# A change to a kernel

A Trainium2 kernel in raw Bass. Each change is traced through the code before it is run; then its result is given, and at the end why.

## The inputs

From the reference program:

~~~python
D_MODEL = 1024
BATCH = 1
SEQ = 2048
DEPTH = 1
DEC_BATCH = 1
DEC_SEQ = 256
PAST_LEN = 128
D_MIX = D_MODEL
D_HYENA = D_MIX // 2
HYENA_GROUPS = 8
HYENA_ORDER = 2
SHORT_CONV = 3
FILTER_BANDS = 16
FILTER_EMB = 1 + 2 * FILTER_BANDS
FILTER_HIDDEN = 64
N_DIR = 2
DECAY_MIN = -math.log(1e-2) / 1.5
DECAY_MAX = -math.log(1e-2) / 0.3
DECAY_SHIFT = 0.05
N_HEADS = 8
QK_NOPE = 64
QK_ROPE = 32
QK_HEAD = QK_NOPE + QK_ROPE
V_HEAD = 64
D_ATTN = N_HEADS * V_HEAD
Q_LORA = 256
KV_LORA = 128
ROPE_THETA = 10000.0
Q_BLOCK = 128
N_EXPERTS = 16
EC_CAPACITY = 2
D_EXPERT = 512
EPS = 1e-6
COL_HYENA = (HYENA_ORDER + 1) * D_HYENA
COL_Q = COL_HYENA + Q_LORA
COL_KV = COL_Q + KV_LORA
D_IN = COL_KV + QK_ROPE
kernel_name = "hymba_hyena_mla_ec_encoder"
~~~

The reference program's inputs, by name, type and shape:

~~~text
x_prompt: float32 [1, 2048, 1024]
x_sample: float32 [1, 256, 1024]
attn_norm: float32 [1, 1024]
w_in: float32 [1, 1024, 1952]
conv_w: float32 [1, 3, 1536]
conv_b: float32 [1, 1536]
filt_w1: float32 [1, 33, 64]
filt_b1: float32 [1, 64]
filt_w2: float32 [1, 64, 64]
filt_b2: float32 [1, 64]
filt_w3: float32 [1, 64, 2048]
filt_freq: float32 [1, 64]
filt_decay: float32 [1, 2, 2, 512]
hyena_bias: float32 [1, 2, 512]
q_a_norm: float32 [1, 256]
w_uq: float32 [1, 256, 768]
kv_a_norm: float32 [1, 128]
w_ukv: float32 [1, 128, 1024]
q_norm: float32 [1, 96]
k_norm: float32 [1, 96]
out_norm: float32 [1, 1024]
w_out: float32 [1, 1024, 1024]
mlp_norm: float32 [1, 1024]
w_router: float32 [1, 1024, 16]
w_gate: float32 [1, 16, 1024, 512]
w_up: float32 [1, 16, 1024, 512]
w_down: float32 [1, 16, 512, 1024]
~~~

## The kernel

This version passes the check below. Parts that the changes do not touch are left out, as marked.

~~~python
import math
from contextlib import ExitStack
import numpy as np
import concourse.bass as bass
from concourse import mybir
F32, F16, BF16 = mybir.dt.float32, mybir.dt.float16, mybir.dt.bfloat16
I32, U32 = mybir.dt.int32, mybir.dt.uint32
ALU = mybir.AluOpType
ACT = mybir.ActivationFunctionType
AX = mybir.AxisListType
P = 128
D = 1024
KD = D // P
GROUPS = (2048, 256)
T = sum(GROUPS)
NT = T // P
NTP = GROUPS[0] // P
DH = 512
CH = 3 * DH
QL, KVL, RD = 256, 128, 32
CM = QL + KVL + RD
NH, ND, QH, VH = 8, 64, 96, 64
E_N, FE = 16, 512
FEAT, FH = 33, 64
# ... lines 25 to 91 left out
    half = w * np.exp(-1j * np.pi * b / N1)
# ... lines 93 to 173 left out
    def sem(name):
        TAKEN.append(nc.alloc_semaphore(prefix + name))
        return TAKEN[-1]
# ... lines 177 to 188 left out
def copy_rows(eng, tile, ap, i, sem, store=False):
    g = int(i >= NTP)
    here = tile_rows(ap, i)
    n = 1 if g else P // (GROUPS[0] // N2)
    for m in range(n):
        part, whole = (tile, here) if g else (tile[m * P // n:(m + 1) * P // n, :], here[m])
        eng.dma_start(*((whole, part) if store else (part, whole))).then_inc(sem, 16)
# ... lines 196 to 198 left out
MOST = 2.0 ** 15
def project(nc, io):
    W = T // 2
    FCH = [(c, min(c + 512, W)) for c in range(0, W, 512)]
    NCH = CH // P
# ... lines 204 to 210 left out
    XB = 3
    T1 = [L // N2 for L in GROUPS]
    F_STEPS = 6 + len(FCH)
    C_PARTS = 4
    KP = KD // C_PARTS
    with ExitStack() as ctx:
        def sb(name, shape, dt=F32):
            return ctx.enter_context(nc.sbuf_tensor("pj_" + name, shape, dt))
        sem = semaphores(nc, ctx, "pj_")
        xT, xL = sb("xT", [P, KD, T], F16), sb("xL", [P, KD, T], F16)
        wch = sb("wch", [P, KD, P])
        wH, wL = ([sb(f"w{n}{b}", [P, KD, P], F16) for b in range(2)] for n in "HL")
        small = sb("small", [P, 2 * C_PARTS + 2 * NCH + 11])
        w_sum = {"c": small[:, 0:C_PARTS], "u": small[:, C_PARTS:C_PARTS + NCH]}
        w_each = {g: small[:, at:at + n] for g, at, n in (("c", C_PARTS + NCH, C_PARTS), ("u", 2 * C_PARTS + NCH, NCH))}
        singles = [small[:, at:at + 1] for at in range(2 * C_PARTS + 2 * NCH, 2 * C_PARTS + 2 * NCH + 11)]
        w_size, w_scale, w_both, w_back = ({g: singles[2 * n + m] for m, g in enumerate("cu")} for n in range(4))
        x_size, x_scale, tiny = singles[8:]
        taps, cbias = sb("taps", [P, 3, NCH]), sb("cbias", [P, NCH])
        c = sb("c", [P, NT, CM])
        eye = sb("eye", [P, P])
        wq, wkv = sb("wq", [P, 2, NH * QH]), sb("wkv", [P, NH * (ND + VH)])
        rope = sb("rope", [P, NT, 2 * RD])
        qan, kvan = sb("qan", [P, 2]), sb("kvan", [P, 1])
        gain, backs = sb("gain", [P, 2, QH]), sb("backs", [P, 2, QH])
        size, size_in = sb("size", [P, 2, 2]), sb("size_in", [P, 2])
# ... lines 237 to 246 left out
        R1 = sb("R1", [P, 66 * (T1[0] + T1[1]) + T + NT * P])
        R2 = sb("R2", [P, 10752])
        def view(region, at, shape):
            n = math.prod(shape[1:])
            flat = region[0:shape[0], at:at + n]
            if len(shape) == 2:
                return flat
            names = "abcd"[:len(shape) - 1]
            return flat.rearrange(f"p ({' '.join(names)}) -> p {' '.join(names)}",
                                  **{a: m for a, m in zip(names, shape[1:])})
        feats, arg, turns, h1, h2 = (view(R1, n * W, [2 * FEAT if n == 0 else P, W]) for n in range(5))
        uP, uS = view(R1, 0, [P, 66 * T1[0]]), view(R1, 66 * T1[0], [P, 66 * T1[1]])
        zc = view(R1, 66 * (T1[0] + T1[1]), [P, T])
# ... lines 260 to 265 stand in the diff
        wc = c[:, NT - KD:, :]
        c_flat = c[:, :, :].rearrange("p t f -> p (t f)")
        w_out = [c_flat[:, b * D:(b + 1) * D] for b in range(2)]
        out_junk = c_flat[:, 2 * D:2 * D + D // 2].bitcast(BF16)
# ... lines 270 to 273 left out
        qk = [view(R2, b * H2 * QH, [P, H2, QH]) for b in range(2)]
        sq = view(R2, 2 * H2 * QH, [P, H2, QH])
        ra, rb = (view(R2, 3 * H2 * QH + b * H2 * RD, [P, H2, RD]) for b in range(2))
        v = [view(R2, 5632 + b * NH * VH, [P, NH, VH]) for b in range(2)]
        parts = [R2[:, 6656 + b * H2 * P:6656 + (b + 1) * H2 * P].bitcast(F16).rearrange("p (s h d) -> p s h d", s=2, h=H2)
                 for b in range(2)]
        ps = ctx.enter_context(nc.psum_tensor("pj_ps", [P, 8, 512], F32))
        pX = [ps[:, 2 * b:2 * b + 2, :].rearrange("p b (k t) -> p (b k) t", t=P) for b in range(2)]
        pC = ps[:, 4, 0:CM]
# ... lines 283 to 286 left out
        pT = ps[:, 7, 0:3 * P]
        pN = ps[:, 7, 3 * P:3 * P + 1]
        pW = {"c": ps[:, 7, 3 * P + 8:3 * P + 8 + C_PARTS], "u": ps[:, 7, 3 * P + 16:3 * P + 16 + NCH]}
        consts, cleared = sem("consts"), sem("cleared")
# ... lines 291 to 296 stand in the diff
        x_sized, cH_made, cL_made, wH_made, wL_made = (
            sem("x_sized"), sem("cH_made"), sem("cL_made"), sem("wH_made"), sem("wL_made"))
        f_made, f_chain, sines, h_stored = sem("f_made"), sem("f_chain"), sem("sines"), sem("h_stored")
        squared, with_eps, have_rstd, normed = sem("squared"), sem("with_eps"), sem("have_rstd"), sem("normed")
        x_turned, x_first, x_second = sem("x_turned"), sem("x_first"), sem("x_second")
        c_made, c_moved, c_squared, with_eps_c, have_rc = (
            sem("c_made"), sem("c_moved"), sem("c_squared"), sem("with_eps_c"), sem("have_rc"))
        scaled, sized, sized_out = sem("scaled"), sem("sized"), sem("sized_out")
        v_squared, v_summed, v_sized, v_scaled = sem("v_squared"), sem("v_summed"), sem("v_sized"), sem("v_scaled")
        w_of_v = wkv[:, :].rearrange("p (h d) -> p h d", h=NH)[:, :, ND:]
# ... lines 307 to 311 left out
        rope_moved, heads_sq, summed = sem("rope_moved"), sem("heads_sq"), sem("summed")
        with_eps2, have_rh, chain, roped = sem("with_eps2"), sem("have_rh"), sem("chain"), sem("roped")
        padded, high_made, low_made = sem("padded"), sem("high_made"), sem("low_made")
        out_done = [sem(f"out_done{b}") for b in range(2)]
# ... lines 316 to 324 stand in the diff
            return q % 2 if q >= SLOTS - NB else 0
        @block.sync
        def _(sp):
            copy_rows(sp, x[0], x_rows(0), 0, x_in[0])
            sp.dma_start(gainx, io["attn_norm"].to_broadcast([P, D])).then_inc(gain_in, 16)
            sp.dma_start(eye[:, :], io["tab_eye"]).then_inc(gain_in, 16)
            for i in range(C_PARTS):
                sp.dma_start(part_of(wc, i), io["w_in"][0, i * KP * P:(i + 1) * KP * P, CH:].rearrange("(k p) f -> p k f", p=P)
                             ).then_inc(wc_in[i], 16)
            copy_rows(sp, x[1], x_rows(1), 1, x_in[1])
            copy_rows(sp, x[2], x_rows(2), 2, x_in[2])
            sp.wait_ge(cleared, 2)
            for half in range(2):
                f, h = slice(half * FEAT, (half + 1) * FEAT), slice(half * FH, (half + 1) * FH)
                for dst, src in ((feats[f, :], io["tab_feats"][:, half * W:(half + 1) * W]), (w1[f, h], io["filt_w1"][0]),
# ... lines 340 to 367 stand in the diff
                if n + 1 < NCH:
                    sp.wait_ge(wL_made, n + 1)
                    load_chunk(sp, n + 1)
                if n == OUT_FROM:
# ... lines 372 to 379 left out
                if n == OUT_FROM + KD // 2 + 1:
                    sp.wait_ge(out_squared, KD)
                    sp.dma_start(io["WS"], out_sum).then_inc(sized_out, 16)
# ... lines 383 to 386 left out
                if 1 <= n <= NCH:
# ... lines 388 to 390 left out
            sp.wait_ge(sized_out, 48)
            sp.wait_ge(h_stored, 32)
            for g in range(2):
                sp.wait_ge(z_out[g], 16 * NCH)
        @block.gpsimd
        def _(pool):
# ... lines 397 to 433 left out
            def low_heads(m):
                pool.wait_ge(high_made, m + 1)
                pool.tensor_tensor(parts[m % 2][:, 1, :, 0:QH], qk[m % 2], parts[m % 2][:, 0, :, 0:QH], ALU.subtract
                                   ).then_inc(low_made, 1)
            for t in range(NT):
# ... lines 439 to 452 stand in the diff
                root_heads(m)
                low_heads(m)
        @block.scalar
        def _(act):
            def square_x(t):
                act.wait_ge(x_in[t % XB], 16 * row_copies(t, XB))
                if t:
                    act.wait_ge(squared, t)
                act.activation(sqx, x[t % XB], ACT.Square, scale=D ** -0.5, accum_out=ms[:, t:t + 1]).then_inc(squared, 1)
            def copy_xT(t):
                act.wait_ge(x_turned, t + 1)
                if t == 0:
# ... lines 465 to 475 stand in the diff
                act.activation(junk[:, :], c[:, t, 0:QL], ACT.Square, scale=QL ** -0.5,
                               accum_out=msc[:, t, 0:1]).then_inc(c_squared, 1)
                act.wait_ge(c_squared, 2 * t + 1)
                act.activation(junk[:, 0:KVL], c[:, t, QL:QL + KVL], ACT.Square, scale=KVL ** -0.5,
                               accum_out=msc[:, t, 1:2]).then_inc(c_squared, 1)
            def sine(n):
                act.wait_ge(f_chain, F_STEPS * (n + 1))
                act.activation((h1, h2)[n], arg, ACT.Sin).then_inc(sines, 1)
            def move_size(g):
# ... lines 485 to 502 stand in the diff
                           accum_out=x_size[:, 0:1]).then_inc(x_sized, 1)
            for i in range(C_PARTS):
                act.wait_ge(wc_in[i], 16)
# ... lines 506 to 532 stand in the diff
                at, (t0, width) = n % NB, BLOCKS[n % NB]
                src, back = pU[n % 2], w_back["u"][:, 0:1]
                act.wait_ge(u_done, n + 1)
                if n == 0:
                    act.wait_ge(w_backed["u"], 1)
                if n >= NB:
                    act.wait_ge(conv, 9 * (n // NB) - (3 if at < 4 else 0))
                if at < 4:
                    last = act.activation(uP[:, T1[0] + t0:T1[0] + t0 + width], src, ACT.Copy, scale=back)
                    if t0 == 0:
                        last = act.activation(uP[:, 65 * T1[0]:66 * T1[0] - 1], src[:, 1:T1[0]], ACT.Copy, scale=back)
                    if at == 0:
                        last = act.activation(uP[:, 1:T1[0]], src[:, width - T1[0]:width - 1], ACT.Copy, scale=back)
                else:
                    act.activation(uS[:, T1[1]:T1[1] + width], src[:, 0:width], ACT.Copy, scale=back)
                    act.activation(uS[:, 65 * T1[1]:66 * T1[1] - 1], src[:, 1:T1[1]], ACT.Copy, scale=back)
                    last = act.activation(uS[:, 1:T1[1]], src[:, width - T1[1]:width - 1], ACT.Copy, scale=back)
                last.then_inc(u_moved, 1)
            def move_z(q):
# ... lines 552 to 557 left out
                act.activation(zst[:, tiles, :], pZ[z_bank(q)][:, 0:width].rearrange("p (i c) -> p i c", c=P), ACT.Copy
                               ).then_inc(z_moved, 1)
            def copy_cT(m):
# ... lines 561 to 563 left out
                act.activation(cT[m % 2][:, :, :], pT.rearrange("p (k t) -> p k t", k=3), ACT.Copy).then_inc(cT_ready, 1)
# ... lines 565 to 570 left out
            def move_k(m):
# ... lines 572 to 576 left out
                act.activation(v[m % 2], of_k[:, :, ND:], ACT.Copy).then_inc(k_moved, 1)
            def square_heads(m):
# ... lines 579 to 583 left out
                act.activation(sq, qk[m % 2], ACT.Square, scale=QH ** -0.5).then_inc(heads_sq, 1)
            def high_heads(m):
# ... lines 586 to 590 left out
                act.activation(parts[m % 2][:, 0, :, 0:QH], qk[m % 2], ACT.Copy).then_inc(high_made, 1)
# ... lines 592 to 633 left out
        def _(pe):
            def turn_x(t):
                pe.wait_ge(normed, t + 1)
# ... lines 637 to 641 left out
            def make_c(t):
                pe.wait_ge(x_second, 2 * t + 2)
                if t:
                    pe.wait_ge(c_moved, t)
                for k in range(KD):
                    if t == 0 and k % KP == 0:
                        pe.wait_ge(cL_made, k // KP + 1)
                    for x, w in ((xT, wcH), (xT, wcL), (xL, wcH)):
                        last = pe.matmul(pC, x[:, k, rows(t)], w[:, k, :], start=(k == 0 and x is xT and w is wcH),
                                         stop=(k == KD - 1 and x is xL))
                last.then_inc(c_made, 1)
            def add_squares(g, n):
                pe.wait_ge(w_squared[g], n)
                pe.matmul(pW[g], ones[:, :], w_sum[g][:, :], start=True, stop=True).then_inc(w_summed[g], 1)
            def hidden(n):
                if n:
                    pe.wait_ge(sines, n)
                else:
                    pe.wait_ge(f_in, 16 * 12)
                for m, (c0, c1) in enumerate(FCH):
                    last = pe.matmul(pF[:, m, 0:c1 - c0], (w1, w2)[n][:, :], (feats, h1)[n][:, c0:c1], start=True, stop=True)
                last.then_inc(f_made, 1)
            pe.wait_ge(gain_in, 32)
            turn_x(0)
            pe.wait_ge(consts, 4)
            add_squares("c", C_PARTS)
            turn_x(1)
            for t in range(NT):
# ... lines 670 to 680 stand in the diff
                ch, (t0, width) = n // NB, BLOCKS[n % NB]
                if n % NB == 0:
                    pe.wait_ge(wL_made, ch + 1)
                if n >= 2:
                    pe.wait_ge(u_moved, n - 1)
                for k in range(KD):
                    for w, x in ((wH, xT), (wH, xL), (wL, xT)):
                        last = pe.matmul(pU[n % 2][:, 0:width], w[ch % 2][:, k, :], x[:, k, t0:t0 + width],
                                         start=(k == 0 and w is wH and x is xT), stop=(k == KD - 1 and w is wL))
# ... lines 690 to 722 left out
            pe.wait_ge(c_moved, NT)
            pe.wait_ge(f_chain, F_STEPS + len(FCH))
# ... lines 725 to 739 left out
        def _(dve):
            dve.memset(w1, 0.0).then_inc(cleared, 1)
            dve.memset(w2, 0.0).then_inc(cleared, 1)
            def norm(t):
# ... lines 744 to 748 left out
                dve.scalar_tensor_tensor(xn[t % 2], x[t % XB], rstd[:, t:t + 1], gainx, ALU.mult, ALU.mult).then_inc(normed, 1)
# ... lines 750 to 754 left out
            def angles(n):
                dve.wait_ge(f_made, n + 1)
                if n:
                    dve.wait_ge(sines, n)
                for m, (c0, c1) in enumerate(FCH):
                    dve.tensor_scalar(arg[:, c0:c1], pF[:, m, 0:c1 - c0], (b1, b2)[n][:, 0:1], fr[:, 0:1], ALU.add, ALU.mult
                                      ).then_inc(f_chain, 1)
                at = F_STEPS * n + len(FCH)
                dve.wait_ge(f_chain, at)
# ... lines 764 to 769 stand in the diff
                    dve.wait_ge(f_chain, at + m)
                    dve.scalar_tensor_tensor(arg, turns, -part, arg, ALU.mult, ALU.add).then_inc(f_chain, 1)
# ... lines 772 to 778 stand in the diff
            def size_gains():
                dve.tensor_scalar(backs[:, :, :], gain[:, :, :], -1.0, None, ALU.mult).then_inc(sized, 1)
                dve.tensor_reduce(size[:, 0, :], gain[:, :, :], AX.X, ALU.max).then_inc(sized, 1)
                dve.wait_ge(sized, 2)
                dve.tensor_reduce(size[:, 1, :], backs[:, :, :], AX.X, ALU.max).then_inc(sized, 1)
                dve.wait_ge(sized, 3)
                dve.scalar_tensor_tensor(size_in[:, :], size[:, 0, :], 1e-18, size[:, 1, :], ALU.max, ALU.max).then_inc(sized, 1)
                dve.wait_ge(sized, 4)
                dve.reciprocal(size[:, 0, :], size_in[:, :]).then_inc(sized, 1)
                dve.wait_ge(sized, 5)
                for g in range(2):
                    dve.tensor_scalar(gain[:, g, :], gain[:, g, :], size[:, 0, g:g + 1], None, ALU.mult).then_inc(scaled, 1)
                dve.scalar_tensor_tensor(size_in[:, 0:1], size_in[:, 0:1], QH ** -0.5, size_in[:, 1:2], ALU.mult, ALU.mult
                                         ).then_inc(sized, 1)
# ... lines 793 to 799 left out
            def find_back(g):
# ... lines 801 to 803 left out
                dve.reciprocal(w_back[g][:, :], w_both[g][:, :]).then_inc(w_backed[g], 1)
            def split_chunk(n):
                dve.wait_ge(wH_made, n + 1)
                dve.scalar_tensor_tensor(wL[n % 2][:, :, :], wch[:, :, :], w_scale["u"][:, 0:1], wH[n % 2][:, :, :],
# ... lines 808 to 810 left out
            norm(1)
            find_back("c")
            for i in range(C_PARTS):
                dve.wait_ge(cH_made, i + 1)
# ... lines 815 to 839 stand in the diff
                dve.memset(edge[:, 66 * T1[g] - 1:66 * T1[g]], 0.0).then_inc(edges, 1)
            dve.wait_ge(c_squared, 2 * NT)
            for b in range(2):
                dve.memset(parts[b][:, :, :, QH:], 0.0).then_inc(padded, 1)
            dve.wait_ge(padded, 2)
            for b in range(2):
                last = dve.memset(parts[b][:, 0, NH:, QH:QH + 1], MAX_UNIT)
# ... lines 847 to 867 left out
            def share_rope(m):
# ... lines 869 to 872 left out
                dve.tensor_copy(qk[m % 2][:, NH:, ND:], c[:, m, QL + KVL:].unsqueeze(1).to_broadcast([P, NH, RD])
# ... lines 874 to 881 left out
            def norm_heads(m):
# ... lines 883 to 885 left out
                for g in range(2):
                    part = xh[:, NH * g:NH * g + NH, :]
                    dve.wait_ge(have_rh, 2 * m + g + 1)
                    dve.tensor_tensor(part, part, rh[:, NH * g:NH * g + NH].unsqueeze(2).to_broadcast([P, NH, QH]), ALU.mult
                                      ).then_inc(chain, 1)
                    dve.wait_ge(chain, 7 * m + 2 * g + 1)
# ... lines 892 to 897 stand in the diff
                dve.tensor_tensor(rb[:, :, 0:half], turn[:, :, half:], nsin, ALU.mult).then_inc(chain, 1)
                dve.tensor_tensor(rb[:, :, half:], turn[:, :, 0:half], sin, ALU.mult).then_inc(chain, 1)
                dve.wait_ge(chain, 7 * m + 7)
                dve.tensor_tensor(turn, ra, rb, ALU.add).then_inc(roped, 1)
            dve.wait_ge(scaled, 6)
            norm_c(0)
            for n in range(SLOTS + 1):
# ... lines 905 to 912 left out
                if n % NB == 2 and n // NB + 1 < NCH:
# ... lines 914 to 933 left out
def load_filters(sp, io, ahead, order, landed):
    for d in range(2):
        at = (2 * d + order) * DH
        sp.dma_start(ahead["w3"][d * FH:(d + 1) * FH, :], io["filt_w3"][0, :, at:at + DH]).then_inc(landed, 16)
        sp.dma_start(ahead["decay"][:, d, :], io["filt_decay"][0, d, order:order + 1, :].to_broadcast([P, DH])).then_inc(landed, 16)
# ... lines 939 to 941 left out
def load_bias(sp, io, ahead, order, landed):
    sp.dma_start(ahead["bias"][:, :], io["hyena_bias"][0, order:order + 1, :].to_broadcast([P, DH])).then_inc(landed, 16)
# ... lines 944 to 948 left out
def attend(nc, io, z, ahead):
# ... lines 950 to 972 left out
    with ExitStack() as ctx:
# ... lines 974 to 977 left out
        sem = semaphores(nc, ctx, "at_")
# ... lines 979 to 984 left out
        scale = sb("scale", [P, 1])
# ... lines 986 to 1040 left out
        def rest(eng, g, half):
            r = g % RING
            eng.wait_ge(p_made, g + 1)
            eng.tensor_tensor(p2[r][:, half, :], pf[:, r, half, :], p1[r][:, half, :], ALU.subtract).then_inc(
                own_done if own(g, half) else others_done, 1)
        @block.sync
        def _(sp):
# ... lines 1048 to 1070 left out
            def put_max(h, b, qb):
                sp.wait_ge(max_moved, NQ * h + qb + 1)
                sp.dma_start(qT[b][QH:QH + 1, 0, qb * QB:(qb + 1) * QB], nmx[:, :]).then_inc(max_in, 16)
# ... lines 1074 to 1147 left out
        def _(act):
            act.dma_start(eye[:, :], io["tab_eye"]).then_inc(eye_in, 16)
            act.dma_start(v[:, :, :], io["V"][0:L, 0, :].rearrange("(k p) d -> p k d", p=P)).then_inc(v_in, 16)
            act.dma_start(scale[:, :], io["S"]).then_inc(consts, 16)
# ... lines 1152 to 1351 left out
             "hidden": sb("hidden", [2 * FH, T]),
# ... lines 1353 to 1365 left out
def first_stage(nc, io, s, order):
# ... lines 1367 to 1370 left out
    with ExitStack() as ctx:
# ... lines 1372 to 1375 left out
        sem = semaphores(nc, ctx, f"fs{order}_")
# ... lines 1377 to 1392 left out
        dft_in, h_made, tapped, sized, summed, mixed = (
            sem("dft_in"), sem("h_made"), sem("tapped"), sem("sized"), sem("summed"), sem("mixed"))
        last_in, topped, normed, inverted = (
            sem("last_in"), sem("topped"), sem("normed"), sem("inverted"))
# ... lines 1397 to 1402 left out
        def _(sp):
            def load_hidden(tokens, sem):
                for d in range(2):
                    sp.dma_start(s["hidden"][d * FH:(d + 1) * FH, tokens], io["H"][:, tokens]).then_inc(sem, 16)
# ... lines 1407 to 1465 left out
        def _(act):
# ... lines 1467 to 1470 left out
            def after(i):
# ... lines 1472 to 1475 left out
                act.activation(size[:, 0, :], s["z"][:, i, 0:DH], ACT.Square, scale=Z_BOUND / MOST,
                               accum_out=s["sizes"][:, i:i + 1]).then_inc(z_squared, 1)
                act.wait_ge(z_squared, i + 1)
                act.wait_ge(tapped, i + 1)
                act.activation(size[:, :, :], tap[:, i % TAPS, :, :], ACT.Abs).then_inc(sized, 1)
            def lag(i):
                b = i % 2
                if closes:
# ... lines 1484 to 1486 left out
                    act.activation(a[:, b, 0, :], pZ[:, 0, :], ACT.Copy).then_inc(z_moved, 1)
                if i >= 2:
                    act.wait_ge(a_out[b], 16 * (i // 2))
                for m in range(2):
                    act.wait_ge(a_made, 2 * i + m + 1)
                    act.activation(a[:, b, 2 + m, :], pA[m][:, i % AB, :], ACT.Copy).then_inc(a_moved, 1)
# ... lines 1493 to 1501 left out
        def _(pe):
# ... lines 1503 to 1550 left out
            def norms(g):
# ... lines 1552 to 1555 left out
                last.then_inc(normed, 1)
# ... lines 1557 to 1567 left out
        def _(dve):
            dve.memset(s["norm"][:, :, :, :], 0.0).then_inc(zeroed, 1)
            if order == 0:
                dve.memset(s["ones"][:, :], 1.0)
                dve.wait_ge(hidden_in, 32)
                dve.memset(s["hidden"][FH:, 0:1], 0.0).then_inc(cleared, 1)
            dve.wait_ge(zeroed, 1)
            def step(i):
# ... lines 1576 to 1578 left out
                if i >= TAPS:
                    dve.wait_ge(mixed, 2 * (i - TAPS) + 2)
                    dve.wait_ge(sized, i - TAPS + 1)
# ... lines 1582 to 1591 left out
            def after(i):
                if order == 0 and i == 0:
                    dve.wait_ge(rest_in, 32)
                    dve.memset(s["hidden"][FH:, GROUPS[0]:GROUPS[0] + 1], 0.0).then_inc(cleared, 1)
                sums = s["norm"][:, group_of(i), :, :]
                dve.wait_ge(sized, i + 1)
# ... lines 1598 to 1612 left out
            def invert(g):
                dve.wait_ge(topped, g + 1)
                dve.wait_ge(normed, g + 1)
# ... lines 1616 to 1630 left out
def spectrum_products(nc, io, s, order):
# ... lines 1632 to 1634 left out
    H = N2
# ... lines 1636 to 1638 left out
    with ExitStack() as ctx:
# ... lines 1640 to 1643 left out
        sem = semaphores(nc, ctx, f"sp{order}_")
# ... lines 1645 to 1654 left out
        total, each, scale, back = sb("total", [P, 2]), sb("each", [P, NT + 4]), sb("scale", [P, 2]), sb("back", [P, 2])
# ... lines 1656 to 1715 left out
        def _(act):
# ... lines 1717 to 1726 left out
            def move_x(n):
# ... lines 1728 to 1730 left out
                act.activation(xs[:, n % 2, :], pX[n % 2][:, :], ACT.Copy, scale=TAB_SCALE ** -2).then_inc(x_moved, 1)
            act.wait_ge(summed, 1)
            act.activation(each[:, 0:NT], pSum[:, 0:NT], ACT.Copy, accum_out=total[:, 0:1]).then_inc(totalled, 1)
            act.activation(each[:, NT:], pSum[:, NT:], ACT.Copy, accum_out=total[:, 1:2]).then_inc(totalled, 1)
# ... lines 1735 to 1786 left out
        def _(dve):
# ... lines 1788 to 1811 left out
            dve.tensor_scalar(sized_by[:, 1:2], total[:, 1:2], 1e-20, 1 / MOST, ALU.add, ALU.mult).then_inc(floored, 1)
# ... lines 1813 to 1831 left out
def merge(nc, io, s):
    ORDER = 1
    PIECES = 2 * KD
    Y_SCALE = 1024.0
    assert Y_SCALE * DH ** 0.5 < MOST
    with ExitStack() as ctx:
# ... lines 1838 to 1841 left out
        sem = semaphores(nc, ctx, "mg_")
# ... lines 1843 to 1845 left out
        wH, wL = [x[:, 0:512] for x in split], [x[:, 512:] for x in split]
        lg = s["hidden"][:, 0:LG_COLUMNS]
        wr = sb("wr", [P, KD, LG_ROWS])
        ogain, w_sum = s["ahead"]["negt"][:, 0:KD], s["ahead"]["negt"][:, KD:2 * KD]
# ... lines 1850 to 1853 left out
        w_size, w_scale, w_both, w_back, tiny = (sb(n, [P, 1]) for n in ("w_size", "w_scale", "w_both", "w_back", "tiny"))
# ... lines 1855 to 1881 left out
        x_in = [sem(f"x_in{b}") for b in range(2)]
# ... lines 1883 to 1892 left out
        w_in = [sem(f"w_in{i}") for i in range(PIECES)]
# ... lines 1894 to 1901 left out
        def _(sp):
# ... lines 1903 to 1912 left out
            for i in range(PIECES):
                k, h = divmod(i, 2)
                sp.dma_start(places[i], io["w_out"][0, k * P:(k + 1) * P, h * 512:(h + 1) * 512]).then_inc(w_in[i], 16)
# ... lines 1916 to 1921 left out
            sp.dma_start(mgain[:, :], io["mlp_norm"].to_broadcast([P, D])).then_inc(mgain_in, 16)
# ... lines 1923 to 1999 left out
        def _(act):
            def square_y(t):
# ... lines 2002 to 2009 left out
                for h in range(2):
                    act.activation(junk[:, h * DH:(h + 1) * DH], y[:, b, h * DH:(h + 1) * DH], ACT.Square,
                                   scale=DH ** -0.5, accum_out=my[:, b, h:h + 1]).then_inc(squared, 1)
# ... lines 2013 to 2019 left out
            def copy_xT(t):
# ... lines 2021 to 2023 left out
                for h in range(2):
                    act.activation(xT[:, 4 * h:4 * h + 4, :], pX[:, 4 * h:4 * h + 4, :], ACT.Copy).then_inc(xT_ready, 1)
            def copy_logits(t):
# ... lines 2027 to 2035 left out
                act.activation(to, of, ACT.Copy, scale=x_back[:, 0:1]).then_inc(lg_ready, 1)
            def high_x(t):
# ... lines 2038 to 2040 left out
                act.activation(parts[t % 2][:, 0, :], xn[:, t % 2, :], ACT.Copy).then_inc(x_high, 1)
# ... lines 2042 to 2045 left out
            def square_x(t):
                b = t % 2
                act.wait_ge(added, 2 * t + 2)
                act.wait_ge(squared, 2 * min(t + 2, NT))
                if t:
                    act.wait_ge(x_squared, t)
                else:
                    act.wait_ge(x_sized, 1)
                if t >= 2:
                    act.wait_ge(root_x, t - 1)
                act.activation(junk[:, :], x2[:, b, :], ACT.Square, scale=D ** -0.5, accum_out=mx[:, b:b + 1]).then_inc(x_squared, 1)
            def high_w(i):
                act.wait_ge(w_in[i], 16)
                if i >= 2:
                    act.wait_ge(wL_made, i - 1)
                act.activation(wH[i], places[i], ACT.Copy, scale=scaled_gain[:, i // 2:i // 2 + 1]).then_inc(wH_made, 1)
            act.wait_ge(w_summed, 1)
            act.activation(w_each[:, :], pW, ACT.Copy, scale=MOST ** -2, accum_out=w_size[:, 0:1]).then_inc(w_sized, 1)
# ... lines 2064 to 2098 left out
        def _(pe):
# ... lines 2100 to 2149 left out
            pe.matmul(pW, ones[:, :], w_sum[:, :], start=True, stop=True).then_inc(w_summed, 1)
# ... lines 2151 to 2169 left out
        def _(dve):
# ... lines 2171 to 2189 left out
            def add(t):
                b = t % 2
                dve.wait_ge(produced, t + 1)
                dve.wait_ge(x_in[b], copies(t) + 16 * ROW_COPIES[t])
# ... lines 2194 to 2226 left out
            dve.reciprocal(w_back[:, :], w_both[:, :]).then_inc(backed, 1)
# ... lines 2228 to 2253 left out
def moe(nc, io):
    with ExitStack() as ctx:
# ... lines 2256 to 2258 left out
        sem = semaphores(nc, ctx, "mo_")
        weights = {"raw": ctx.enter_context(nc.sbuf_tensor("mo_raw", [P, 2, KD, FE], F32)),
                   "sums": ctx.enter_context(nc.sbuf_tensor("mo_sums", [P, W_PARTS], F32)),
                   "ones": ctx.enter_context(nc.sbuf_tensor("mo_ones", [P, P], F32)),
                   "tiny": ctx.enter_context(nc.sbuf_tensor("mo_tiny", [P, 2], F32)),
                   "size": ctx.enter_context(nc.sbuf_tensor("mo_size", [P, 4 + W_PARTS], F32)),
# ... lines 2265 to 2274 left out
def load_gate_up(eng, io, weights, e, i):
    rows = slice(i % 2 * D // 2, (i % 2 + 1) * D // 2)
    in_ = io[("w_gate", "w_up")[i // 2]][0, e, rows, :]
    eng.dma_start(part_of(weights["raw"], i), in_.rearrange("(k p) f -> p k f", p=P)).then_inc(weights["raw_in"][i], 16)
def part_of(w, i):
    g, half = divmod(i, 2)
    return w[:, g, half * KD // 2:(half + 1) * KD // 2, :]
def square_part(act, weights, e, i, junk):
# ... lines 2283 to 2285 left out
    act.activation(junk, part_of(weights["raw"], i), ACT.Square, scale=1 / MOST,
                   accum_out=weights["sums"][:, i:i + 1]).then_inc(weights["squared"], 1)
def add_squares(pe, weights, out, e):
    pe.wait_ge(weights["squared"], W_PARTS * e + W_PARTS)
    if not (isinstance(e, int) and e == 0):
        pe.wait_ge(weights["sized"], e)
    pe.matmul(out, weights["ones"][:, :], weights["sums"][:, :], start=True, stop=True).then_inc(weights["summed"], 1)
def move_size(act, weights, total, e):
    act.wait_ge(weights["summed"], e + 1)
    if not (isinstance(e, int) and e == 0):
        act.wait_ge(weights["floored"], e)
    act.activation(weights["size"][:, 4:], total, ACT.Copy, accum_out=weights["size"][:, 0:1]).then_inc(weights["sized"], 1)
def find_scale(pool, weights, e, b):
    size, tiny = weights["size"], weights["tiny"]
    pool.wait_ge(weights["sized"], e + 1)
# ... lines 2301 to 2306 left out
    pool.tensor_tensor(weights["scale"][b][:, :], size[:, 1:2], tiny[:, 1:2], ALU.pow).then_inc(weights["powered"], 1)
# ... lines 2308 to 2313 left out
def make_lo(eng, weights, e, b, i):
    eng.wait_ge(weights["hi_made"], W_PARTS * e + i + 1)
    eng.scalar_tensor_tensor(part_of(weights["lo"][b], i), part_of(weights["raw"], i), weights["scale"][b][:, 0:1],
                             part_of(weights["hi"][b], i), ALU.mult, ALU.subtract).then_inc(weights["lo_made"], 1)
def load_down(eng, io, weights, e, i):
    in_ = io["w_down"][0, e, i * FE // D_PARTS:(i + 1) * FE // D_PARTS, :]
    eng.dma_start(down_part(weights["down"], i), in_.rearrange("(k p) f -> p k f", p=P)).then_inc(weights["down_in"][i], 16)
# ... lines 2321 to 2323 left out
def choose(nc, io, chosen, weights):
    NC, NJ = len(SLOT_TILES), NTP // 4 + 1
    H = P // 2
# ... lines 2327 to 2330 left out
    with ExitStack() as ctx:
# ... lines 2332 to 2335 left out
        sem = semaphores(nc, ctx, "ch_")
# ... lines 2337 to 2351 left out
        nothing = sb("nothing", [P, 2, E_N], F16)
# ... lines 2353 to 2362 left out
        pC = ps("pC", [P, 512])[:, 0:2 * 3 * E_N].rearrange("p (g j e) -> p g j e", g=2, j=3)
        pP = ps("pP", [P, 512])
        before, before_s = pP[:, 0:NP * E_N].rearrange("p (t e) -> p t e", e=E_N), pP[0:H, NP * E_N:(NP + NS) * E_N].rearrange("p (t e) -> p t e", e=E_N)
# ... lines 2366 to 2378 left out
        def _(sp):
# ... lines 2380 to 2389 left out
            for n in range(4):
                rows = io["AF"][n * 4 * P:(n + 1) * 4 * P, :].rearrange("(p q) e -> p q e", q=4)
                sp.dma_start(rows, ex[:, 1:NJ, n, :]).then_inc(af_out, 16)
                sp.dma_start(io["AF"][GROUPS[0] + n * H:GROUPS[0] + (n + 1) * H, :], ex[0:H, 0, n, :]).then_inc(af_out, 16)
# ... lines 2394 to 2477 left out
        def _(act):
# ... lines 2479 to 2488 left out
            for t in range(NP + NS):
                n = P if t < NP else H
                spots = in_b[0:n, t, :, :, :].rearrange("p g b e -> p (g b e)")
                act.activation(spots, spots, ACT.Copy, scale=ids[0:n, t:t + 1]).then_inc(numbered, 1)
        @block.vector
        def _(dve):
# ... lines 2495 to 2513 left out
                made = dve.scalar_tensor_tensor(lo, raw, weights["scale"][0][:, 0:1], hi, ALU.mult, ALU.subtract)
# ... lines 2515 to 2545 left out
            for to, op in ((over, ALU.is_gt), (tied, ALU.is_equal)):
                for p, t, of, g in lines:
                    n = t.stop - t.start
                    dve.tensor_tensor(to[p, t, :], of, least[p, g, :].unsqueeze(1).to_broadcast([p.stop, n, E_N]), op).then_inc(merged, 1)
# ... lines 2550 to 2606 left out
def experts(nc, io, chosen, weights):
# ... lines 2608 to 2610 left out
    with ExitStack() as ctx:
# ... lines 2612 to 2615 left out
        sem = semaphores(nc, ctx, "ex_")
        hi, lo, wd = weights["hi"], weights["lo"], weights["down"]
        x_scale, scale, tiny = weights["x_scale"], weights["scale"], weights["tiny"]
# ... lines 2619 to 2626 left out
        both, back = sb("both", [P, 1]), [sb(f"back{b}", [P, 1]) for b in range(2)]
# ... lines 2628 to 2769 left out
        def _(act):
# ... lines 2771 to 2795 left out
            def square_d(e, i, more):
# ... lines 2797 to 2803 left out
                act.activation(junk[:, :].rearrange("p (k f) -> p k f", f=D), down_part(wd, i), ACT.Square, scale=1 / MOST,
                               accum_out=d_sums[:, i:i + 1]).then_inc(d_squared, 1)
# ... lines 2806 to 3108 left out
def build(nc, io, phases=PHASES):
# ... lines 3110 to 3118 left out
    io = {name: nc.dram_tensor("in_" + name, laid_shape(name), F32, kind="ExternalInput").ap() for name in INPUTS}
    for name, a in tables().items():
        arrays[name] = a
        io[name] = nc.dram_tensor(name, a.shape, F32, kind="ExternalInput").ap()
    for name, shape in SCRATCH.items():
        io[name] = nc.dram_tensor("s_" + name, shape, F32, kind="Internal").ap()
    for name, L in (("y_prompt", GROUPS[0]), ("y_sample", GROUPS[1])):
        io[name] = nc.dram_tensor(name, (1, L, D), F32, kind="ExternalOutput").ap()
# ... lines 3127 to 3129 left out
~~~

## The check

Each version is built for the chip and then run in the instruction-level simulator with its race detector on. The run must end, and the outputs must be finite and agree with the reference within bounds. A version can fail by a data race, a semaphore race, a deadlock, NaN or inf, wrong values, a read of memory that it has not written, or a refusal by the build. The simulator fills memory that was never written with NaN and refuses most reads of bytes that still belong to an earlier tile.

## Change 1, to the kernel above

~~~diff
--- before.py
+++ after.py
@@ -260,6 +260,7 @@
         zst = view(R1, 66 * (T1[0] + T1[1]) + T, [P, NT, P])
         x = [view(R2, b * D, [P, D]) for b in range(XB)]
         xn = [view(R2, (XB + b) * D, [P, D]) for b in range(2)]
+        sizing = [wch, view(R1, 5 * W, [P, KD, P])]
         gainx, squares = view(R2, 5 * D, [P, D]), R2[:, 6 * D:7 * D].bitcast(BF16)
         sqx, v_junk = squares[:, 0:D], squares[:, D:D + NH * VH].rearrange("p (h d) -> p h d", h=NH)
         junk = squares[:, D + NH * VH:D + NH * VH + QL]
@@ -291,6 +292,7 @@
         x_in = [sem(f"x_in{b}") for b in range(XB)]
         gain_in, wc_in, f_in, lt_in, taps_in = sem("gain_in"), [sem(f"wc_in{i}") for i in range(C_PARTS)], sem("f_in"), sem("lt_in"), sem("taps_in")
         wch_in, out_gain_in, out_squared = sem("wch_in"), sem("out_gain_in"), sem("out_squared")
+        sizing_in = [wch_in, sem("spare_in")]
         out_in = [sem(f"out_in{b}") for b in range(2)]
         w_squared, w_summed, w_sized, w_scaled, w_multiplied, w_backed = (
             {g: sem(f"{g}_{n}") for g in "cu"} for n in ("squared_w", "summed_w", "sized_w", "scaled_w", "multiplied", "backed"))
@@ -316,9 +318,9 @@
         block = ctx.enter_context(nc.Block())
         def x_rows(t):
             return io["x_sample"][0] if t >= NTP else io["x_prompt"][0]
-        def load_chunk(eng, n):
-            eng.dma_start(wch[:, :, :], io["w_in"][0, :, n * P:(n + 1) * P].rearrange("(k p) f -> p k f", p=P)
-                          ).then_inc(wch_in, 16)
+        def load_chunk(eng, n, b=0):
+            eng.dma_start(sizing[b][:, :, :], io["w_in"][0, :, n * P:(n + 1) * P].rearrange("(k p) f -> p k f", p=P)
+                          ).then_inc(sizing_in[b], 16)
         def part_of(w, i):
             return w[:, i * KP:(i + 1) * KP, :]
         def z_bank(q):
@@ -340,28 +342,28 @@
                                  (w2[h, h], io["filt_w2"][0]), (b1[h, :], io["filt_b1"]), (b2[h, :], io["filt_b2"]),
                                  (fr[h, :], io["filt_freq"])):
                     sp.dma_start(dst, src).then_inc(f_in, 16)
-            sp.dma_start(qan[:, :], io["q_a_norm"]).then_inc(lt_in, 16)
-            sp.dma_start(kvan[:, :], io["kv_a_norm"]).then_inc(lt_in, 16)
-            sp.dma_start(gain[:, 0, :], io["q_norm"].to_broadcast([P, QH])).then_inc(lt_in, 16)
-            sp.dma_start(gain[:, 1, :], io["k_norm"].to_broadcast([P, QH])).then_inc(lt_in, 16)
-            sp.dma_start(wkv[:, :], io["w_ukv"][0]).then_inc(lt_in, 16)
-            sp.dma_start(wq[:, :, :], io["w_uq"][0].rearrange("(k p) f -> p k f", p=P)).then_inc(lt_in, 16)
+            for t in range(XB, NT):
+                sp.wait_ge(normed, t - XB + 1)
+                copy_rows(sp, x[t % XB], x_rows(t), t, x_in[t % XB])
+                if t == XB + 1:
+                    sp.dma_start(qan[:, :], io["q_a_norm"]).then_inc(lt_in, 16)
+                    sp.dma_start(kvan[:, :], io["kv_a_norm"]).then_inc(lt_in, 16)
+                    sp.dma_start(gain[:, 0, :], io["q_norm"].to_broadcast([P, QH])).then_inc(lt_in, 16)
+                    sp.dma_start(gain[:, 1, :], io["k_norm"].to_broadcast([P, QH])).then_inc(lt_in, 16)
+                    sp.dma_start(wkv[:, :], io["w_ukv"][0]).then_inc(lt_in, 16)
+                    sp.dma_start(wq[:, :, :], io["w_uq"][0].rearrange("(k p) f -> p k f", p=P)).then_inc(lt_in, 16)
+                if t >= 6:
+                    if t >= 8:
+                        sp.wait_ge(w_squared["u"], t - 7)
+                    load_chunk(sp, t - 6, t % 2)
+            sp.wait_ge(w_squared["u"], NCH - 1)
+            load_chunk(sp, 0)
             sp.dma_start(rope[:, :, :], io["tab_rope"].rearrange("(n p) c -> p n c", p=P)).then_inc(lt_in, 16)
             for m in range(3):
                 sp.dma_start(taps[:, m, :], io["conv_w"][:, m * NCH:(m + 1) * NCH]).then_inc(taps_in, 16)
             sp.dma_start(cbias[:, :], io["conv_b"]).then_inc(taps_in, 16)
-            for t in range(XB, NT):
-                sp.wait_ge(normed, t - XB + 1)
-                copy_rows(sp, x[t % XB], x_rows(t), t, x_in[t % XB])
-                if t >= 6:
-                    sp.wait_ge(w_squared["u"], t - 5)
-                    load_chunk(sp, (t - 5) % NCH)
-                if t == 12:
-                    sp.wait_ge(sized, 6)
-                    sp.dma_start(io["S"], size_in[:, 0:1]).then_inc(sized_out, 16)
-                    sp.wait_ge(sines, 2)
-                    for half in range(2):
-                        sp.dma_start(io["H"][:, half * W:(half + 1) * W], h2[half * FH:(half + 1) * FH, :]).then_inc(h_stored, 16)
+            sp.wait_ge(sized, 6)
+            sp.dma_start(io["S"], size_in[:, 0:1]).then_inc(sized_out, 16)
             sp.wait_ge(v_scaled, 2)
             sp.dma_start(io["VS"], v_back[:, :]).then_inc(sized_out, 16)
             for n in range(NCH + 2):
@@ -439,14 +441,13 @@
                 root_x(t)
                 if t == 0:
                     bound_x()
-                if t == 1:
                     scale_w("c")
-                if t == NT - 2:
+                if t == NT - 1:
                     scale_w("u")
-                if t == NT // 2 + 2:
+                if t == NT // 2 + 3:
                     pool.wait_ge(v_sized, 1)
                     pool.tensor_tensor(v_scale[:, :], v_size[:, :], mhalf[:, 0:1], ALU.pow).then_inc(v_sized, 1)
-                if t == NT // 2 + 3:
+                if t == NT // 2 + 4:
                     root_c(0)
             root_c(1)
             for m in range(NT):
@@ -465,11 +466,7 @@
                     act.wait_ge(x_sized, 3)
                 for k in (slice(0, KD // 2), slice(KD // 2, KD)):
                     act.activation(xT[:, k, rows(t)], pX[t % 2][:, k, :], ACT.Copy, scale=x_scale[:, 0:1]).then_inc(x_first, 1)
-            def copy_c(t):
-                act.wait_ge(c_made, t + 1)
-                if t == 0:
-                    act.wait_ge(w_backed["c"], 1)
-                act.activation(c[:, t, :], pC, ACT.Copy, scale=w_back["c"][:, 0:1]).then_inc(c_moved, 1)
+            def square_c(t):
                 act.wait_ge(c_moved, t + 1)
                 if t:
                     act.wait_ge(c_squared, 2 * t)
@@ -485,18 +482,17 @@
                 act.wait_ge(w_summed[g], 1)
                 act.activation(w_each[g][:, :], pW[g], ACT.Copy, accum_out=w_size[g][:, 0:1]).then_inc(w_sized[g], 1)
             def square_chunk(n):
-                act.wait_ge(wch_in, 16 * (n + 1))
+                act.wait_ge(sizing_in[n % 2], 16 * (n // 2) + 16)
                 if n >= 2:
                     act.wait_ge(w_squared["u"], n - 1)
-                act.activation(wH[n % 2][:, :, :], wch[:, :, :], ACT.Square, scale=1 / MOST, accum_out=w_sum["u"][:, n:n + 1]
+                act.activation(wH[n % 2][:, :, :], sizing[n % 2][:, :, :], ACT.Square, scale=1 / MOST, accum_out=w_sum["u"][:, n:n + 1]
                                ).then_inc(w_squared["u"], 1)
             def split_chunk(n):
-                act.wait_ge(wch_in, 16 * (NCH + n + 1))
+                act.wait_ge(wch_in, 16 * (NCH // 2 + n + 1))
                 if n == 0:
                     act.wait_ge(w_scaled["u"], 1)
                     act.wait_ge(w_squared["u"], NCH)
                 act.activation(wH[n % 2][:, :, :], wch[:, :, :], ACT.Copy, scale=w_scale["u"][:, 0:1]).then_inc(wH_made, 1)
-            load_chunk(act, 0)
             square_x(0)
             act.wait_ge(gain_in, 32)
             act.activation(wL[0][:, :, :].rearrange("p k f -> p (k f)"), gainx, ACT.Square, scale=D ** 0.5 / MOST,
@@ -506,27 +502,32 @@
                 act.activation(part_of(wcH, i), part_of(wc, i), ACT.Square, scale=1 / MOST, accum_out=w_sum["c"][:, i:i + 1]
                                ).then_inc(w_squared["c"], 1)
             copy_xT(0)
+            move_size("c")
             square_x(1)
-            move_size("c")
             act.wait_ge(w_scaled["c"], 1)
             act.wait_ge(w_squared["c"], C_PARTS)
             for i in range(C_PARTS):
                 act.activation(part_of(wcH, i), part_of(wc, i), ACT.Copy, scale=w_scale["c"][:, 0:1]).then_inc(cH_made, 1)
-            for t in range(NT):
-                if t + 2 < NT:
-                    square_x(t + 2)
+            square_x(2)
+            for t in range(NT + 1):
                 if t + 1 < NT:
                     copy_xT(t + 1)
-                copy_c(t)
-                if 2 <= t < NCH + 2:
-                    square_chunk(t - 2)
-                if t == NCH + 2:
+                if t:
+                    square_c(t - 1)
+                if 4 <= t < NCH + 4:
+                    square_chunk(t - 4)
+                if t + 3 < NT:
+                    square_x(t + 3)
+                if t == NCH + 4:
                     move_size("u")
-                if t == NCH + 3:
                     split_chunk(0)
-                if t in (3, 9):
+                if t in (5, 11):
                     sine(t // 6)
-                if t == 5:
+                if t == 11:
+                    act.wait_ge(sines, 2)
+                    for half in range(2):
+                        act.dma_start(io["H"][:, half * W:(half + 1) * W], h2[half * FH:(half + 1) * FH, :]).then_inc(h_stored, 16)
+                if t == 7:
                     act.wait_ge(scaled, 3)
                     act.activation(v_junk[:, :, :], w_of_v, ACT.Square, accum_out=v_sq[:, 0:1]).then_inc(v_squared, 1)
             def move_u(n):
@@ -670,11 +671,11 @@
                 if 1 < t + 1 < NT:
                     turn_x(t + 1)
                 make_c(t)
-                if t == NCH + 2:
+                if t == NCH + 3:
                     add_squares("u", NCH)
-                if t in (0, 5):
-                    hidden(t // 5)
-                if t == 6:
+                if t in (1, 6):
+                    hidden(t // 6)
+                if t == 8:
                     pe.wait_ge(v_squared, 1)
                     pe.matmul(pN, ones[:, :], v_sq[:, :], start=True, stop=True).then_inc(v_summed, 1)
             def products(n):
@@ -764,6 +765,11 @@
                 dve.tensor_scalar(turns, arg, 1 / (2 * math.pi), ROUND, ALU.mult, ALU.add).then_inc(f_chain, 1)
                 dve.wait_ge(f_chain, at + 1)
                 dve.tensor_scalar(turns, turns, ROUND, None, ALU.subtract).then_inc(f_chain, 1)
+            def move_c(t):
+                dve.wait_ge(c_made, t + 1)
+                if t == 0:
+                    dve.wait_ge(w_backed["c"], 1)
+                dve.tensor_scalar(c[:, t, :], pC, w_back["c"][:, 0:1], None, ALU.mult).then_inc(c_moved, 1)
             def fold(n):
                 at = F_STEPS * n + len(FCH) + 2
                 for m, part in enumerate(TWO_PI):
@@ -772,7 +778,7 @@
                 dve.wait_ge(f_chain, at + 3)
                 dve.tensor_scalar(arg, arg, PI_BELOW, -PI_BELOW, ALU.min, ALU.max).then_inc(f_chain, 1)
             def scale_weights():
-                dve.wait_ge(lt_in, 16 * 7)
+                dve.wait_ge(lt_in, 16 * 6)
                 for k in range(2):
                     dve.tensor_scalar(wq[:, k, :], wq[:, k, :], qan[:, k:k + 1], None, ALU.mult).then_inc(scaled, 1)
                 dve.tensor_scalar(wkv[:, :], wkv[:, :], kvan[:, 0:1], None, ALU.mult).then_inc(scaled, 1)
@@ -815,25 +821,28 @@
                 dve.scalar_tensor_tensor(part_of(wcL, i), part_of(wc, i), w_scale["c"][:, 0:1], part_of(wcH, i),
                                          ALU.mult, ALU.subtract).then_inc(cL_made, 1)
             for t in range(NT):
+                if t:
+                    move_c(t - 1)
                 if t + 2 < NT:
                     norm(t + 2)
                 if t + 1 < NT:
                     copy_xT(t + 1)
-                if t in (1, 7):
+                if t in (2, 8):
                     angles(t // 6)
-                if t in (2, 8):
+                if t in (3, 9):
                     fold(t // 6)
-                if t == 4:
+                if t == 5:
                     scale_weights()
-                if t == 5:
+                if t == 6:
                     size_gains()
-                if t == 8:
+                if t == 10:
                     bound_values()
-                if t == 12:
+                if t == 14:
                     scale_values()
-                if t == NCH + 3:
+                if t == NT - 1:
                     find_back("u")
                     split_chunk(0)
+            move_c(NT - 1)
             dve.wait_ge(h_stored, 32)
             for g, edge in enumerate((uP, uS)):
                 dve.memset(edge[:, 0:1], 0.0).then_inc(edges, 1)
@@ -892,6 +901,8 @@
                     dve.tensor_tensor(part, part, gain[:, g, :].unsqueeze(1).to_broadcast([P, NH, QH]), ALU.mult
                                       ).then_inc(chain, 1)
                 dve.wait_ge(chain, 7 * m + 4)
+                if m == 0:
+                    dve.wait_ge(lt_in, 16 * 7)
                 cos, nsin, sin = (rope[:, m, n0:n1].unsqueeze(1).to_broadcast([P, H2, n1 - n0])
                                   for n0, n1 in ((0, RD), (RD, RD + half), (RD + half, 2 * RD)))
                 dve.tensor_tensor(ra, turn, cos, ALU.mult).then_inc(chain, 1)
~~~

### Trace

1. The hunks in order.
   - `sizing = [wch, view(R1, 5 * W, ...)]`: a second staging buffer in R1.
   - `sizing_in = [wch_in, sem("spare_in")]`: a semaphore for it.
   - `load_chunk(eng, n, b=0)`: picks buffer and semaphore.
   - sync: the six `lt_in` loads move to t == 4, chunk loads are re-paced, rope and taps come after the x loop, and the S store follows; the H store leaves this queue.
   - gpsimd: `scale_w("c")` at t=0, `scale_w("u")` at 17, `v_scale` at 12, `root_c(0)` at 13.
   - scalar: `copy_c` becomes `square_c`; `square_chunk` and `split_chunk` counts change; loop of NT+1 trips, H store added.
   - tensor: `add_squares("u")` 14→15, `hidden` (0,5)→(1,6), the `pN` matmul 6→8.
   - vector: `move_c` added; `angles` (1,7)→(2,8), `fold` (2,8)→(3,9), others later; `lt_in` 96 and later 112.

2. Constants: NT=18, NCH=12, W=1152, KD=8. With T1=(32,4), R1 has 66*36+2304+2304 = 6984 columns. The spare view is 5760..6784, inside R1. `h2` is 4608..5760, so it ends where the spare starts. `zst` (4680..6984) overlaps the spare, and its writer `move_z` is on ScalarE after `split_chunk(0)` waited `w_squared["u"]` 12. That overlap closes.

3. Chunk loads. At t=6 chunk 0 goes to wch, at t=7 chunk 1 to the spare. At t=8 `wait_ge(w_squared["u"], 1)` frees wch for chunk 2, and at t=17 the wait is 10, which frees the spare (chunk 9 squared) for chunk 11. Then a wait for 11 (chunk 10 squared) precedes the reload of chunk 0. `wch_in` gets 6*16=96 and then 112; `split_chunk(0)` waits 16*(6+0+1)=112. `square_chunk(10)` waits 96 and `square_chunk(11)` waits 96 on the spare. One load is outstanding per buffer, so the partial-increment hazard that the Trainium skill's page "DMA: Bandwidth & Descriptors" warns of does not arise.

4. Can the x loads and the chunk waits lock each other? Scalar trip n+4 squares chunk n, loaded at sync trip n+6. That trip waits `normed` n+4 (vector trip n+2, fed by `square_x(n+4)` at scalar trip n+1) and `w_squared` n-1 (scalar trip n+2). Everything needed is earlier. For n=11: sync t=17, scalar t=15. Closed.

5. Start: scalar does `copy_xT(0)`, then `move_size("c")`, then `square_x(1)`. gpsimd t=0 does `bound_x` and `scale_w("c")`, needing `w_sized`, which needs `add_squares("c", ...)` after `turn_x(0)`. `find_back("c")` follows `norm(1)`, which needs `square_x(1)` after `move_size`. No cycle.

6. Tail: `add_squares("u")` at tensor t=15 waits `w_squared` 12 from scalar t=15. Scalar t=15 needs `turn_x(16)`, issued earlier in tensor t=15. `split_chunk(0)` at scalar t=16 waits for `scale_w("u")` at gpsimd t=17, whose `root_x(17)` depends on `square_x(17)` at scalar t=14. Vector t=17 runs `move_c(16)` first, and `make_c(17)` can then proceed. Closed.

7. `lt_in`: is the wait for 96 mixed with the rope increment? Rope is issued after `w_squared["u"]` reaches 11, at scalar t=14, which follows `c_moved` 14 at vector t=14, long after `scale_weights` at t=5. Printed waits are ordered. The rope table is read after `if m == 0: dve.wait_ge(lt_in, 16 * 7)`.

8. `move_c`: `tensor_scalar` reads fp32 PSUM bank 4 with an SBUF pointer scalar, legal on VectorE. `c_made` t+1 precedes it, and `make_c(t+1)` waits `c_moved` t+1. For t=10 it overwrites the first tile of `wc`; the low parts were read on VectorE after `cH_made` 4, and TensorE waits for `cL_made` 4 in `make_c(0)`, ahead of the `c_made` that VectorE waits for. Later readers of c stand behind `c_squared` 36. Closed.

9. H store on the scalar queue: `wait_ge(sines, 2)` precedes it, and `h_stored` 32 still gates vector's `edge` memsets. The filter chain: `hidden(0)` at tensor 1, `angles(0)` at vector 2, `fold(0)` at 3, `sine(0)` at scalar 5, `hidden(1)` at tensor 6, `angles(1)` at vector 8, `fold(1)` at 9, `sine(1)` at 11. No cycle.

10. PSUM banks. `pX` takes 0..3 and `pC` takes 416 columns of bank 4; both are busy during the filter steps. `pF[:, m, 0:c1-c0]` has m=0,1,2 with widths 512, 512, 128. The line defining `pF` is left out. The only free banks are 5, 6 and 7, and bank 4 has just 96 columns left, so `pF[:, 2, :]` very probably sits in bank 7. `pN` is column 384 of bank 7, on all partitions.

11. Before the change, was the `pN` matmul ordered against `angles(1)`? The matmul was in tensor trip 6. `angles(1)` was in vector trip 7, behind `copy_xT(8)`, whose data comes from `turn_x(8)` in tensor trip 7, after `pN` in PE program order. The read therefore followed the `pN` write.

12. After the change the matmul is at the end of tensor trip 8, and `angles(1)` is in vector trip 8 behind `copy_xT(9)`. That needs only `turn_x(9)`, issued at the start of tensor trip 8, before `make_c(8)` and `pN`. So the write no longer precedes the read by any wait. In the opposite direction, `pN` waits `normed` 10 (vector 7), `x_second` 18 (vector 7), `c_moved` 8 (the first work of vector 8) and `v_squared` 1 (scalar 7, gated by `scaled` 3). None follows `angles(1)`. VectorE reading `pF[:, 2, 0:128]` and PE writing `pN` in bank 7 are unordered.

13. Could distance hide it? `make_c(8)` is 24 matmuls of 416 columns, about 4.2 µs warm. Vector meanwhile does `norm(10)`, two halves of `copy_xT(9)` and two 512-column `angles` reads, also about 4 µs. The windows lie close together. The Trainium skill's "PSUM — Partial Sum Buffer" says that two engines collide on one bank and quadrant even at disjoint columns, and asks for guarding by bank.

14. Other bank 7 users: `add_squares("u")` at tensor 15 is after `bound_values` (vector 10) through `c_moved` 15. `hidden(1)` waits `sines` 1, after `angles(0)`. `move_size("c")` precedes tensor trip 1 through `cL_made`. These close.

15. Weighing: staging buffers, counts and queue order hold. The one open place is bank 7, with `pN` against `angles(1)`, where the old cross-trip order is lost. It rests on an inferred placement of `pF` and on disjoint columns, so it is likely but not certain. The forecast is a PSUM bank conflict.

Verdict before the run: it fails with a data race (chance of passing: 45 in 100).

### Result

The version failed with a data race.

~~~text
PsumBankConflict: PSUM bank conflict (core 0): DVE READ(pj_ps) and the earlier PE WRITE(pj_ps) both use PSUM bank 7, partitions 0-31, and nothing orders them: the earlier instruction is PE instruction #304 and engine DVE is only synchronized with PE instructions through #279.
Prior Instruction I-1984 :  PE Matmult wait:S[pj_v_squared]>=1 out=[dt.float32@pj_ps_set+3968:[[4096, 128], [1, 1]]] in=[dt.float32@pj_v_sq_set:[[1, 128], [1, 1]], dt.float32@pj_ones_set:[[128, 128], [1, 128]]] start_tensor_calc=True stop_tensor_calc=True tile_size=(128, 128) tile_position=(0, 0)  update:S[pj_v_summed]++1
Current Instruction I-4545 : DVE TensorScalarPtr out=[dt.float32@pj_R1_set+2176:[[6984, 128], [1, 128]]] in=[dt.float32@pj_ps_set+3584:[[4096, 128], [1, 128]], dt.float32@pj_b2_set:[[1, 128], [1, 1]], dt.float32@pj_fr_set:[[1, 128], [1, 1]]] op0=AluOpType.add reverse0=False op1=AluOpType.mult reverse1=False apply_transpose=False is_tensor_scalar_addr=False is_scalar_tensor_tensor=False is_tensor_tensor_scan=False negate_second_output=False  update:S[pj_f_chain]++1
~~~

## Trying a fix

Step 12 found it: PE #304, in bank 7 at +3968, is the `pN` matmul; the DVE read at +3584 is `angles(1)`, synchronized only through #279, before `make_c(8)`'s 24 matmuls. The repair must put `pN` ahead of `turn_x(9)`: tensor trip 7 restores the old one-trip lead.

~~~diff
--- before.py
+++ after.py
@@ -676,5 +676,5 @@
                 if t in (1, 6):
                     hidden(t // 6)
-                if t == 8:
+                if t == 7:
                     pe.wait_ge(v_squared, 1)
                     pe.matmul(pN, ones[:, :], v_sq[:, :], start=True, stop=True).then_inc(v_summed, 1)
~~~

`pN` now precedes `turn_x(9)` on the PE queue, so the wait that showed #279 to DVE covers it before `angles(1)`. The new risk is a cycle: tensor trip 7 waits for scalar trip 7, which needs `turn_x(8)`, `c_moved` 7, chunk 3, x tile 10 (for `square_x(10)`) and `scaled` 3, all obtainable without `pN`. No count changes. `hidden(1)` still precedes `pN`, and `bound_values` follows. A hidden second fault in the left-out lines remains possible. Chance of passing: 87 in 100.

The patched version passed the check.

The run confirms that the conflict is gone and that trip 7 makes no cycle. The patched version was not run on a chip. The patch cures the fault without a new wait; the DVE wait that it uses stands in left-out lines of `copy_xT`. It gives up one trip of the matmul's move from 6 to 8. The word "must" in the try is too strong: `dve.wait_ge(v_summed, 1)` before `angles(1)` would order the pair with `pN` left in trip 8, since `pN` waits for nothing that follows `angles(1)`. That version was not run.

## Why change 1 failed

The deciding rule is that two engines need an order per bank and quadrant, whatever columns they touch. It is in the message and in the Trainium skill's "PSUM — Partial Sum Buffer", which reports an error and wrong reads even at disjoint columns. Before the change, only the x-tile handshake supplied that order. The results on the chip can be wrong whenever the two accesses overlap in time.

The trace in hindsight. The forecast before the run was right, by the right cause; step 12 decided it. Step 4 is false in "`normed` n+4 (vector trip n+2, fed by `square_x(n+4)` at scalar trip n+1)": the value n+4 comes from `norm(n+3)`, vector trip n+1, fed by `square_x(n+3)`, scalar trip n; its conclusion stands. Step 10 guessed the place of `pF`, whose definition is left out; the operand offset 3584 settles that its third part starts bank 7. Steps 11 and 12 relied on the left-out wait of the vector engine's `copy_xT`; the count 279 and the pass of the patched version fit it. Step 13's timing estimate settles nothing, since the checker asks for an order. The trace named no second fault, and the patched version showed none.

To carry over. When a software pipeline is shifted, list every pair of engines that share a PSUM bank and quadrant, disjoint columns included, and recheck which wait orders each pair: an order borrowed from another tile's handshake can be lost when one side moves relative to the other.
